# A change to a kernel

A Trainium2 kernel in raw Bass. Each change is traced through the code before it is run; then its result is given, and at the end why.

## The inputs

From the reference program:

~~~python
D_MODEL = 1024
BATCH = 1
SEQ = 256
DEPTH = 2
GDN_HEADS = 4
GDN_DK = 128
GDN_DV = 128
CONV_WIDTH = 4
GDN_CHUNK = 64
ATT_HEADS = 4
ATT_DH = 128
IDX_HEADS = 4
IDX_DH = 64
TOPK_MAX = 256
Q_BLOCK = 128
GLA_HEADS = 4
GLA_DK = D_MODEL // 2 // GLA_HEADS
GLA_DV = D_MODEL // GLA_HEADS
GLA_RANK = 16
GLA_TAU = 16.0
GLA_CHUNK = 64
N_GROUPS = 4
EXPERTS_PER_GROUP = 8
N_EXPERTS = N_GROUPS * EXPERTS_PER_GROUP
TOP_K_EXPERTS = 2
D_EXPERT = 512
MOE_BLOCK = 128
ROPE_THETA = 10000.0
EPS = 1e-6
GDN_QK = GDN_HEADS * GDN_DK
GDN_V = GDN_HEADS * GDN_DV
ATT_W = ATT_HEADS * ATT_DH
EVEN_SPLITS = [GDN_QK, GDN_QK, GDN_V, GDN_V, GDN_HEADS, GDN_HEADS,
               ATT_W, ATT_W, ATT_W, IDX_HEADS * IDX_DH, IDX_DH, IDX_HEADS]
EVEN_IN = int(sum(EVEN_SPLITS))
EVEN_MIX = GDN_V + ATT_W
ODD_SPLITS = [GLA_HEADS * GLA_DK, GLA_HEADS * GLA_DK, GLA_HEADS * GLA_DV,
              GLA_HEADS * GLA_DV, GLA_RANK]
ODD_IN = int(sum(ODD_SPLITS))
ODD_MIX = GLA_HEADS * GLA_DV
def setup_inputs(seed=0):
    out = dict(first_inputs(seed))
    for name, value in second_inputs(seed + 1).items():
        if name != "x":
            out[name + "_2"] = value
    return out
def setup_inputs(seed=0):
    import zlib
    import numpy as np
    out = dict(_drawn_inputs(seed))
    spreads = {}
    factors = {'norm_mix': 2.814,
     'gdn_dt_bias': 8.0,
     'gdn_out_norm': 6.363,
     'gla_b_gate2': 3.718,
     'gla_out_norm': 8.0,
     'router_group_b': 8.0,
     'router_exp_b': 5.638,
     'b_gate_2': 8.0,
     'b_forget_2': 64.0,
     'mla_q_norm_2': 8.0,
     'mla_kv_norm_2': 8.0,
     'conv_b_2': 5.904,
     'conv_ln_g_2': 7.117,
     'conv_ln_b_2': 8.0,
     'b_router_group_2': 8.0,
     'b_router_expert_2': 7.271}
    for name, (base, spread) in spreads.items():
        noise = np.random.default_rng([zlib.crc32(name.encode()), seed]).standard_normal(out[name].shape)
        drawn = base * np.exp(spread * noise) if base else spread * noise
        out[name] = jnp.asarray(drawn.astype(out[name].dtype))
    for name, factor in factors.items():
        out[name] = (out[name] * factor).astype(out[name].dtype)
    return out
~~~

## The kernel

This version passes the check below. Parts that the changes do not touch are left out, as marked.

~~~python
from contextlib import ExitStack
import concourse.bass as bass
import concourse.mybir as mybir
import numpy as np
ALU = mybir.AluOpType
ACT = mybir.ActivationFunctionType
F32 = mybir.dt.float32
I32 = mybir.dt.int32
U32 = mybir.dt.uint32
AX = mybir.AxisListType
P = 128
D = 1024
KD = D // P
S = 256
NT = S // P
H = 4
CH = 64
NCH = S // CH
# ... lines 19 to 23 left out
NR = 6
SLOT = 4096
# ... lines 26 to 30 left out
QA, KA, VA, ZA, BA, QB, KB, VB, QI, KI, WI = 0, 512, 1024, 1536, 2048, 2056, 2568, 3080, 3592, 3848, 3912
MIX2 = dict(cq=0, ckv=256, kr=384, sbq=416, sbv=928, conv=1184, fxq=1696, fxv=2208, ff=2464, gate=2468)
def constant_columns():
# ... lines 34 to 39 left out
    def rotation(half, heads, width, first=0):
        r = np.zeros((P, P))
        for h in range(heads):
            for j in range(half):
                a, b = first + h * width + j, first + h * width + half + j
# ... lines 45 to 56 left out
    c = {
# ... lines 58 to 68 left out
        "blk16": ((i[:, None] // 16) == (i[None, :] // 16)) * 1.0,
        "off16": ((i[:, None] // 16) != (i[None, :] // 16)) * 1.0,
# ... lines 71 to 76 stand in the diff
        "slots": np.broadcast_to(np.arange(1, CAP + 1), (P, CAP)),
        "iota": np.broadcast_to(np.arange(E), (P, E)),
        "inv": inv,
        "small": np.broadcast_to(np.array([1e-6, 1e-5, 1.0, np.log(128.0 ** -0.5), 0.0]), (P, 5)),
# ... lines 81 to 84 left out
def rows(v):
    return np.broadcast_to(np.asarray(v).reshape(1, -1), (P, np.asarray(v).size))
# ... lines 87 to 91 left out
def parameter_columns(a):
    c = {"c": cols(a["c"][0]), "final": cols(a["final_norm"])}
    for l in range(2):
        c[f"ada_b{l}"] = cols(a["ada_b"][l])
        c[f"norm_mix{l}"] = cols(a["norm_mix"][l])
        c[f"norm_ffn{l}"] = cols(a["norm_ffn"][l])
        c[f"rw{l}"] = router_columns(a["router_group_w"][l], a["router_exp_w"][l].transpose(1, 0, 2).reshape(D, E))
# ... lines 99 to 117 left out
class Engine:
# ... lines 119 to 124 left out
    def skip(self, name, n=1):
        base, k = self.seen.setdefault(name, (0, 0))
        self.seen[name] = (base, k + n)
    def due(self, name, n=1):
        if self.loops:
            assert name in self.loops[-1][0] or n == 0, f"{name} in a loop"
        self.skip(name, n)
        return self.value(name)
    def enter(self, i, per, start=0):
        saved = {}
        for name, k in per.items():
# ... lines 136 to 138 left out
        self.loops.append((per, saved))
    def leave(self, passes):
        per, saved = self.loops.pop()
        for name, k in per.items():
            assert self.seen[name][1] == k, (name, self.seen[name][1], k)
            base, n = saved[name]
# ... lines 145 to 151 stand in the diff
gates_ready gate_pre cums_ready cums_read decay_pre decay_ready qk_ready qkn_ready
mats_ready scales_ready tri_ready tri_read kv_ready kv_read
# ... lines 154 to 161 left out
stored
""".split()
# ... lines 164 to 170 stand in the diff
        for m in range(4):
            for n in ("step", "column", "row", "loaded", "up", "silu", "hid", "used"):
                sems[f"over_{n}{m}"] = ctx.enter_context(nc.semaphore(f"over_{n}{m}"))
        for s in range(NR):
            sems[f"slot{s}"] = ctx.enter_context(nc.semaphore(f"slot{s}"))
        def view(at, *dims):
            n = int(np.prod(dims))
            assert 0 <= at and at + n <= slab_words, (at, dims, slab_words)
            v = slab[:, at:at + n]
            if len(dims) == 2:
                v = v.rearrange("p (a b) -> p a b", a=dims[0])
            if len(dims) == 3:
                v = v.rearrange("p (a b c) -> p a b c", a=dims[0], b=dims[1])
            return v
        ring = view(0, NR, SLOT)
        VEC = NR * SLOT
        vec = view(VEC, vec_w)
        XO = VEC + vec_w
# ... lines 189 to 192 left out
        AO = HO + KD * S + 2 * S
        AEND = slab_words
        def v(name, *dims):
            at, n = vec_at[name]
            return view(VEC + at, *(dims or (n,)))
# ... lines 198 to 209 left out
        def over(ap, *dims):
            return ap.unsqueeze(1).broadcast_to([ap.shape[0], *dims, ap.shape[-1]])
        def along(ap, n):
            return ap.unsqueeze(len(ap.shape)).broadcast_to([*ap.shape, n])
        mm = nc.tensor.matmul
        V, A, G = nc.vector, nc.scalar, nc.gpsimd
# ... lines 216 to 218 left out
        def sl(s, k, at=0, n=None):
            w = SLOT // k
            return ring[:, s, :].rearrange("p (k n) -> p k n", k=k)[:, :, at:at + (n or w)]
        def fill_cols(w, c0, n, extra=()):
            def f(s):
                r = [(sl(s, KD, 0, n), kxn(w, c0, n))]
                at = n
                for c, m in extra:
                    r.append((sl(s, KD, at, m), kxn(w, c, m)))
                    at += m
                return r
            return f
        def ada_fills(l):
            return [fill_cols(a["ada_w"][l], 512 * j, 512) for j in range(12)]
# ... lines 233 to 241 stand in the diff
        def moe1_fills(l, i):
            def up(w, e):
                return lambda s: [(sl(s, KD), a[w][l, e].rearrange("(k p) n -> p k n", p=P))]
            def down(e):
                return lambda s: [(sl(s, 4), a["exp_w2"][l, e].rearrange("(k p) n -> p k n", p=P))]
            return [up(w, 2 * i + j) for w in ("exp_w1", "exp_w3") for j in range(2)] + [down(2 * i + j) for j in range(2)]
        def moe2_fills(l, i):
            def gate_up(e):
                def f(s):
                    return [(sl(s, KD, 256 * j, 256), a[w][l, e].rearrange("(k p) n -> p k n", p=P))
                            for j, w in enumerate(("w_exp_gate_2", "w_exp_up_2"))]
                return f
            def down(e):
                def f(s):
                    return [(sl(s, 4)[:, 2 * j:2 * j + 2, :],
# ... lines 257 to 259 left out
        def mix2_fills(l):
# ... lines 261 to 265 left out
            def gate(dc):
                def f(s):
                    return [(sl(s, KD)[:, :, 128 * n:128 * n + 128], kxn(w, MIX2["gate"] + n * D + dc * P, P))
                            for n in range(4)]
                return f
            def branch(j):
                def f(s):
                    return [(sl(s, 4)[:, 2 * i:2 * i + 2, :],
                             a["w_branch_2"][l, 2 * j + i].rearrange("(k p) n -> p k n", p=P)) for i in range(2)]
                return f
            return [fill_cols(w, 0, 416, ((MIX2["ff"], 4),)), fill_cols(w, MIX2["sbq"], 512),
                    fill_cols(w, MIX2["sbv"], 256, ((MIX2["fxv"], 256),)), fill_cols(w, MIX2["conv"], 512),
# ... lines 278 to 285 stand in the diff
        MOE2_FREE = [1, 1, 2, 3, 3, 4]
        UNITS = {1: 3, 2: 4}
        PASSES = {1: E // 2, 2: E // 4}
# ... lines 289 to 291 left out
        def _(sp):
            sp.dma_start(xT, a["xT"].rearrange("(k p) n -> p k n", p=P)).then_inc(sems["inputs_in"], 16)
            at = [0, 0, [None] * NR]
            def fill(f, free):
                s = at[0] % NR
                if at[2][s] is not None:
                    sp.wait_ge(sems["unit_done"], at[2][s])
                for dst, src in f(s):
                    sp.dma_start(dst, src).then_inc(sems[f"slot{s}"], 16)
                at[2][s] = free
                at[0] += 1
            def phase(fills, free, units):
                for f, u in zip(fills, free):
                    fill(f, at[1] + u)
                at[1] += units
            def experts(l, kind, pass_fills, free):
                first, units, passes = at[1], UNITS[kind], PASSES[kind]
                for f, u in zip(pass_fills(l, 0), free):
                    fill(f, first + u)
                with sp.Fori(1, passes) as i:
                    for j, f in enumerate(pass_fills(l, i)):
                        s = (at[0] + j) % NR
                        sp.wait_ge(sems["unit_done"], (i - 1) * units + (first + free[j]))
                        for dst, src in f(s):
                            sp.dma_start(dst, src).then_inc(sems[f"slot{s}"], 16)
                at[1] = first + passes * units
# ... lines 318 to 325 stand in the diff
                experts(l, 1, moe1_fills, MOE1_FREE)
            for l in range(2):
                phase(mix2_fills(l), MIX2_FREE, MIX2_UNITS)
                experts(l, 2, moe2_fills, MOE2_FREE)
            sp.wait_ge(sems["x_ready"], 7)
            sp.dma_start(out.rearrange("(k p) n -> p k n", p=P), xT).then_inc(sems["stored"], 16)
            sp.wait_ge(sems["stored"], 16)
        PER = AO
        modc = view(PER, 48)
# ... lines 335 to 342 stand in the diff
            q.e.wait_ge(sems[f"slot{s}"], q.due(f"slot{s}", 16 * dmas))
            return s
        def accumulate(out_ap, pairs):
            for n, (lhs, rhs) in enumerate(pairs):
                ins = mm(out_ap, lhs, rhs, start=(n == 0), stop=(n == len(pairs) - 1), skip_group_check=True)
            return ins
        class Units:
            def __init__(self, q):
                self.q, self.n = q, 0
            def bank(self):
                if self.n >= 4:
                    q = self.q
                    q.e.wait_ge(sems["lin_read"], q.due("lin_read"))
                self.n += 1
                return (self.n - 1) % 4
            def end(self):
                q = self.q
                q.e.wait_ge(sems["lin_read"], q.due("lin_read", min(4, self.n)))
        def pe_features(u, s, src, c0, n=2, k=KD):
            b = u.bank()
            for j in range(n):
                ins = accumulate(psum[:, b, S * j:S * j + S],
                                 [(sl(s, k)[:, i, c0 + P * j:c0 + P * j + P], src[:, i, :]) for i in range(k)])
            ins.then_inc(sems["unit_done"], 1)
        def pe_tokens(u, s, src, c0, n, tile, k=KD):
            b = u.bank()
            accumulate(psum[:, b, 0:n], [(src[:, i, P * tile:P * tile + P], sl(s, k)[:, i, c0:c0 + n])
                                         for i in range(k)]).then_inc(sems["unit_done"], 1)
        def act_unit(q, b, dst, func=ACT.Copy, n=512, shape=None, **kw):
            q.e.wait_ge(sems["unit_done"], q.due("unit_done"))
# ... lines 373 to 375 left out
            return A.activation(dst, src, func, **kw).then_inc(sems["lin_read"], 1)
        def pe_square_sum(q, sq, chunks=KD, dst=None, n=S):
            q.e.wait_ge(sems["sq_ready"], q.due("sq_ready"))
            accumulate(banks(7, 1, n) if dst is None else dst,
# ... lines 380 to 386 left out
        def act_norm(q):
            A.activation(NSQ, xT, ACT.Square).then_inc(sems["sq_ready"], 1)
            act_rstd(q, rstd[:, 0, :], banks(7, 1, S), D, EPS6).then_inc(sems["rstd_ready"], 1)
        def dve_norm(q, gain, shift, dst):
            q.e.wait_ge(sems["rstd_ready"], q.due("rstd_ready"))
            V.tensor_tensor(dst, xT, over(rstd[:, 0, :], KD), ALU.mult).then_inc(sems["dve_step"], 1)
            q.e.wait_ge(sems["dve_step"], q.due("dve_step"))
            for k in range(KD):
                if shift is None:
                    ins = V.tensor_scalar(dst[:, k, :], dst[:, k, :], gain[:, k:k + 1], None, ALU.mult)
                else:
# ... lines 398 to 415 stand in the diff
                                   op0=ALU.add, op1=ALU.mult).then_inc(sems["dve_step"], 1)
            q.e.wait_ge(sems["dve_step"], q.due("dve_step"))
        def pe_out(q, src):
            u = Units(q)
            for j in range(2):
                s = slot(q)
                for n in range(2):
                    pe_features(u, s, src, 2 * P * n)
            q.skip("lin_read", 3)
        def dve_residual(q, gate0):
            for b in range(4):
                q.e.wait_ge(sems["unit_done"], q.due("unit_done"))
                for j in range(2):
                    k = 2 * b + j
                    ins = V.scalar_tensor_tensor(out=xT[:, k, :], in0=psum[:, b, S * j:S * j + S],
                                                 scalar=modc[:, gate0 + k:gate0 + k + 1], in1=xT[:, k, :],
                                                 op0=ALU.mult, op1=ALU.add)
                if b < 3:
                    ins.then_inc(sems["lin_read"], 1)
            q.skip("lin_read", 3)
            return ins
        class Attention:
# ... lines 438 to 452 left out
                                       op0=ALU.mult, op1=op).then_inc(sems["dve_step"], 1)
                q.e.wait_ge(sems["dve_step"], q.due("dve_step"))
# ... lines 455 to 463 left out
                V.reciprocal(self.sums[:, t, :], self.sums[:, t, :]).then_inc(sems["dve_step"], 1)
                q.e.wait_ge(sems["dve_step"], q.due("dve_step"))
# ... lines 466 to 475 left out
            def act_turned(self, q):
                q.e.wait_ge(sems["turned"], q.due("turned"))
                A.activation(self.pT, banks(4, 3, H, 3, P), ACT.Copy).then_inc(sems["turned_read"], 1)
            def pe_values(self, q, v_of, out_of):
                q.e.wait_ge(sems["turned_read"], q.due("turned_read"))
                for j in range(H):
                    h = self.order[j]
                    o = out_of(h)
                    mm(o, v_of(h, 0), self.pT[:, j, 0:2, :].rearrange("p a b -> p (a b)"), start=True, stop=False,
                       skip_group_check=True)
                    ins = mm(o[:, P:S], v_of(h, 1), self.pT[:, j, 2, :], start=False, stop=True, skip_group_check=True)
# ... lines 487 to 491 left out
        PI = 3.1415925
        pre = view(A0, 12, S + 3)
# ... lines 494 to 499 stand in the diff
        qi, ki = view(R0 + 3072, 2, S), view(R0 + 3584, S)
        cosA, sinA, cosI, sinI = (view(R0 + 3840 + S * j, S) for j in range(4))
# ... lines 502 to 508 left out
            V.tensor_copy(tab_f, tab_pos).then_inc(sems["dve_step"], 1)
            q.e.wait_ge(sems["dve_step"], q.due("dve_step"))
            for j, pos in ((0, 0), (1, 0), (2, 1)):
                V.tensor_scalar(tab_r, tab_f[:, pos, :], inv[:, j:j + 1], None, ALU.mult).then_inc(sems["dve_step"], 1)
                q.e.wait_ge(sems["dve_step"], q.due("dve_step"))
                V.tensor_scalar(tab_k, tab_r, 1.0 / TWO_PI, ROUND, ALU.mult, ALU.add).then_inc(sems["dve_step"], 1)
                q.e.wait_ge(sems["dve_step"], q.due("dve_step"))
                V.tensor_scalar(tab_k, tab_k, ROUND, None, ALU.subtract).then_inc(sems["dve_step"], 1)
                q.e.wait_ge(sems["dve_step"], q.due("dve_step"))
                V.scalar_tensor_tensor(out=tab_r, in0=tab_k, scalar=-C1, in1=tab_r, op0=ALU.mult, op1=ALU.add).then_inc(sems["dve_step"], 1)
                q.e.wait_ge(sems["dve_step"], q.due("dve_step"))
                V.scalar_tensor_tensor(out=tab_r, in0=tab_k, scalar=-C2, in1=tab_r, op0=ALU.mult, op1=ALU.add).then_inc(sems["dve_step"], 1)
                q.e.wait_ge(sems["dve_step"], q.due("dve_step"))
                V.tensor_scalar(tab_arg[:, j, 0, :], tab_r, PI, -PI, ALU.min, ALU.max)
                V.tensor_scalar(tab_r, tab_r, np.pi / 2, None, ALU.add).then_inc(sems["dve_step"], 1)
                q.e.wait_ge(sems["dve_step"], q.due("dve_step"))
                V.tensor_scalar(tab_k, tab_r, PI, -TWO_PI, ALU.is_gt, ALU.mult).then_inc(sems["dve_step"], 1)
                q.e.wait_ge(sems["dve_step"], q.due("dve_step"))
                V.tensor_tensor(tab_r, tab_r, tab_k, ALU.add).then_inc(sems["dve_step"], 1)
                q.e.wait_ge(sems["dve_step"], q.due("dve_step"))
                ins = V.tensor_scalar(tab_arg[:, j, 1, :], tab_r, PI, -PI, ALU.min, ALU.max)
                if j < 2:
                    ins.then_inc(sems["dve_step"], 1)
                    q.e.wait_ge(sems["dve_step"], q.due("dve_step"))
# ... lines 533 to 539 left out
        def pe_even_in(q):
            u = Units(q)
            q.e.wait_ge(sems["norm_ready"], q.due("norm_ready"))
            for j in range(3):
                s = slot(q)
# ... lines 545 to 552 left out
            ins.then_inc(sems["unit_done"], 1)
# ... lines 554 to 557 left out
            ins.then_inc(sems["unit_done"], 1)
# ... lines 559 to 590 left out
        def dve_conv(q):
            q.e.wait_ge(sems["lin_read"], q.due("lin_read", 6))
# ... lines 593 to 602 left out
                    ins.then_inc(sems["dve_step"], 1)
                    q.e.wait_ge(sems["dve_step"], q.due("dve_step"))
# ... lines 605 to 618 left out
        def dve_rope(q):
            q.e.wait_ge(sems["lin_read"], q.due("lin_read", 11))
# ... lines 621 to 625 left out
                V.tensor_tensor(x, x, over(c, n), ALU.mult).then_inc(sems["dve_step"], 1)
                q.e.wait_ge(sems["dve_step"], q.due("dve_step"))
                ins = V.tensor_tensor(x, x, t1[:, 0:n, :], ALU.add)
                if n > 1:
                    ins.then_inc(sems["dve_step"], 1)
                    q.e.wait_ge(sems["dve_step"], q.due("dve_step"))
# ... lines 632 to 640 left out
        def act_relu(q):
            for t in range(NT):
# ... lines 643 to 645 left out
                A.activation(relu, banks(4 + 2 * t, 2, H, S), ACT.Relu, scale=1.0).then_inc(sems["relu_ready"], 1)
        def dve_keep(q, t):
            q.e.wait_ge(sems["relu_ready"], q.due("relu_ready"))
# ... lines 649 to 651 left out
                    V.tensor_scalar(score, relu[:, n, :], w, None, ALU.mult).then_inc(sems["dve_step"], 1)
                    q.e.wait_ge(sems["dve_step"], q.due("dve_step"))
                else:
                    V.scalar_tensor_tensor(out=score, in0=relu[:, n, :], scalar=w, in1=score,
                                           op0=ALU.mult, op1=ALU.add).then_inc(sems["dve_step"], 1)
                    q.e.wait_ge(sems["dve_step"], q.due("dve_step"))
# ... lines 658 to 663 left out
                V.max(best, work).then_inc(sems["dve_step"], 1)
                q.e.wait_ge(sems["dve_step"], q.due("dve_step"))
                V.match_replace(work, best, work, TAKEN).then_inc(sems["dve_step"], 1)
                q.e.wait_ge(sems["dve_step"], q.due("dve_step"))
            V.tensor_scalar(keep[:, t, :], work, (NEG + TAKEN) / 2, OFF, ALU.is_gt, ALU.mult).then_inc(sems["dve_step"], 1)
            q.e.wait_ge(sems["dve_step"], q.due("dve_step"))
            return V.tensor_tensor(keep[:, t, :], keep[:, t, :], causal, ALU.add)
# ... lines 671 to 680 stand in the diff
            q.e.wait_ge(sems["attn_ready"], q.due("attn_ready"))
            A.activation(mix[:, 4:8, :], banks(0, 2, H, S), ACT.Copy).then_inc(sems["attn_read"], 1)
        def dve_sparse(q):
            for t in range(NT):
                dve_keep(q, t).then_inc(sems["dve_step"], 1)
                q.e.wait_ge(sems["dve_step"], q.due("dve_step"))
# ... lines 687 to 730 left out
            q.e.wait_ge(sems["dve_step"], q.due("dve_step"))
            V.scalar_tensor_tensor(out=g2, in0=g1, scalar=-1.0, in1=g1, op0=ALU.mult, op1=ALU.max).then_inc(sems["dve_step"], 1)
            q.e.wait_ge(sems["dve_step"], q.due("dve_step"))
# ... lines 734 to 743 left out
            V.tensor_tensor(g1, g1, g3, ALU.add).then_inc(sems["dve_step"], 1)
            q.e.wait_ge(sems["dve_step"], q.due("dve_step"))
# ... lines 746 to 762 left out
            V.tensor_copy(cN, psum[:, 6, 0:TH]).then_inc(sems["dve_step"], 1)
            q.e.wait_ge(sems["dve_step"], q.due("dve_step"))
# ... lines 765 to 874 left out
        def dve_inverse(q):
# ... lines 876 to 880 left out
            V.tensor_tensor(Lt, b02, blk, ALU.mult).then_inc(sems["dve_step"], 1)
            q.e.wait_ge(sems["dve_step"], q.due("dve_step"))
# ... lines 883 to 902 left out
            V.tensor_tensor(kv, kv, wide, ALU.subtract).then_inc(sems["tri_read"], 1)
            q.e.wait_ge(sems["tri_ready"], q.due("tri_ready"))
# ... lines 905 to 917 stand in the diff
                ins.then_inc(sems["dstate_ready"], 1)
                for h in range(H):
                    o = banks(4, 2, H, S)[:, h, CH * c:CH * c + CH]
                    mm(o, Sst[:, h, :], cv[:, h, CH * c:CH * c + CH], start=True, stop=False, skip_group_check=True)
# ... lines 922 to 929 stand in the diff
            q.e.wait_ge(sems["state_ready"], q.due("state_ready"))
            for c in range(NCH):
# ... lines 932 to 936 left out
                if c < NCH - 1:
# ... lines 938 to 944 left out
            q.skip("dstate_ready")
            q.skip("scan_out")
            q.skip("state_ready", NCH - 1)
        def act_delta_out(q):
            q.e.wait_ge(sems["scan_out"], q.due("scan_out", NCH))
# ... lines 950 to 961 left out
            V.tensor_tensor(mix[:, 0:H, :], banks(4, 2, H, S), nsq[:, H:, :], ALU.mult).then_inc(sems["dve_step"], 1)
            q.e.wait_ge(sems["dve_step"], q.due("dve_step"))
# ... lines 964 to 978 left out
        def act_even(q):
# ... lines 980 to 982 left out
            act_delta_norm(q)
            act_delta_norm2(q)
# ... lines 985 to 994 stand in the diff
            q.e.wait_ge(sems["attn_read"], q.due("attn_read"))
            dve_gates(q)
# ... lines 997 to 1003 left out
            dve_residual(q, 16).then_inc(sems["x_ready"], 1)
            q.e.wait_ge(sems["x_ready"], q.due("x_ready"))
        gq, gk = view(A0, H, S), view(A0 + 1024, H, S)
        gv = view(A0 + 2048, NT, D)
# ... lines 1008 to 1015 left out
        ebl = view(A0 + 17664, H * NCH)
        gsq = hT
        def pe_gla_in(q):
            u = Units(q)
            q.e.wait_ge(sems["norm_ready"], q.due("norm_ready"))
            s = slot(q)
            accumulate(psum[0:16, 5, 0:S], [(sl(s, KD)[:, k, 0:16], hT[:, k, :]) for k in range(KD)])\
                .then_inc(sems["unit_done"], 1)
            for j in range(2):
                s = slot(q)
                for n in range(2):
                    pe_features(u, s, hT, 2 * P * n)
                if j == 0:
                    q.e.wait_ge(sems["glr_ready"], q.due("glr_ready"))
# ... lines 1030 to 1032 left out
            for j in range(2):
                s = slot(q)
                for t in range(NT):
                    pe_tokens(u, s, hT, 0, 512, t)
            for j in range(2):
                s = slot(q)
# ... lines 1039 to 1041 left out
        def act_gla_in(q):
            q.e.wait_ge(sems["unit_done"], q.due("unit_done"))
            A.activation(glr[0:16, :], psum[0:16, 5, 0:S], ACT.Copy).then_inc(sems["glr_ready"], 1)
# ... lines 1045 to 1056 left out
        def dve_gla_gates(q):
# ... lines 1058 to 1061 left out
            ins.then_inc(sems["dve_step"], 1)
            q.e.wait_ge(sems["dve_step"], q.due("dve_step"))
            V.scalar_tensor_tensor(out=eq, in0=la, scalar=-1.0, in1=la, op0=ALU.mult, op1=ALU.max).then_inc(sems["gexp_pre"], 1)
            q.e.wait_ge(sems["gexp_ready"], q.due("gexp_ready"))
            V.scalar_tensor_tensor(out=ek, in0=la, scalar=0.0, in1=eq, op0=ALU.min, op1=ALU.subtract).then_inc(sems["dve_step"], 1)
            q.e.wait_ge(sems["dve_step"], q.due("dve_step"))
            for h in range(H):
                ins = V.tensor_tensor_scan(la[:, h, :], v("run"), ek[:, h, :], 0.0, ALU.mult, ALU.add)
            ins.then_inc(sems["dve_step"], 1)
            q.e.wait_ge(sems["dve_step"], q.due("dve_step"))
            c = la.rearrange("p h (c i) -> p (h c) i", i=CH)
            mid, last = c[:, :, CH // 2 - 1], c[:, :, CH - 1]
            cut = 80.0 * TAU
            V.tensor_tensor(eq.rearrange("p h (c i) -> p (h c) i", i=CH), c, along(mid, CH), ALU.subtract).then_inc(sems["dve_step"], 1)
            q.e.wait_ge(sems["dve_step"], q.due("dve_step"))
# ... lines 1077 to 1079 left out
            V.tensor_copy(ebl, last).then_inc(sems["gscan_ready"], 1)
# ... lines 1081 to 1092 left out
        def dve_gla_qk(q):
            q.e.wait_ge(sems["gexp_ready"], q.due("gexp_ready"))
            q.e.wait_ge(sems["lin_read"], q.due("lin_read", 12))
# ... lines 1096 to 1119 left out
        def pe_gla_scan(q):
            q.e.wait_ge(sems["att_read"], q.due("att_read"))
            outs = banks(4, 4, 2 * H, S)
            for c in range(NCH):
# ... lines 1124 to 1130 left out
                for h in range(H):
                    for i in range(2):
                        o = outs[:, 2 * h + i, CH * c:CH * c + CH]
                        mm(o, gS[:, h, P * i:P * i + P], eb[:, h, CH * c:CH * c + CH], start=True, stop=False, skip_group_check=True)
                        ins = mm(o, gv[:, t, S * h + P * i:S * h + P * i + P], att[:, par, t * H + h, :], start=False, stop=True,
                                 skip_group_check=True)
# ... lines 1137 to 1147 left out
        def act_gla_out(q):
            q.e.wait_ge(sems["scan_out"], q.due("scan_out", NCH))
# ... lines 1150 to 1182 left out
        def dve_gla(q):
# ... lines 1184 to 1189 left out
            dve_residual(q, 16).then_inc(sems["x_ready"], 1)
            q.e.wait_ge(sems["x_ready"], q.due("x_ready"))
# ... lines 1192 to 1220 left out
        def pe_route(q, src, rw):
# ... lines 1222 to 1232 left out
            accumulate(psum[:, 7, 192:224], [(ones, chosen[:, t, :]) for t in range(NT)]).then_inc(sems["ranks_ready"], 1)
# ... lines 1234 to 1308 left out
        def act_route(q):
# ... lines 1310 to 1314 left out
            A.activation(xN, banks(0, 4, NT, D), ACT.Copy).then_inc(sems["tokens_ready"], 1)
# ... lines 1316 to 1332 left out
        def pe_pair(q, kind, pair, first, last):
# ... lines 1334 to 1367 left out
            for half in range(2):
                for f in range(fc):
                    for e in range(2):
                        row = f if kind == 1 else 2 * e + f
                        ins = mm(psum[CAP * e:CAP * e + CAP, 2 + half, :], hidT[:, f, CAP * e:CAP * e + CAP],
                                 sl(down[e], 4)[:, row, 512 * half:512 * half + 512], start=(f == 0), stop=(f == fc - 1),
                                 skip_group_check=True)
# ... lines 1375 to 1379 left out
        def act_gathered(q):
            q.e.wait_ge(sems["gathered"], q.due("gathered"))
            A.activation(xg[:, 0:4, :], banks(2, 1, 4, P), ACT.Copy).then_inc(sems["xg_ready"], 1)
# ... lines 1383 to 1385 left out
        def act_pair(q, kind, last):
# ... lines 1387 to 1392 left out
            A.activation(hidT[:, 0:f // P, :], banks(0, 1, f // P, P), ACT.Copy).then_inc(sems["hidT_ready"], 1)
            q.e.wait_ge(sems["unit_done"], q.due("unit_done", 2 if kind == 1 else 1))
            A.activation(ysl[:, 0:512], psum[:, 2, :], ACT.Copy).then_inc(sems["results_ready"], 1)
# ... lines 1396 to 1412 left out
        def experts_of(i, g, pairs, ahead=0):
            first = 2 * (i * pairs + g + ahead)
            return slice(first, first + 2) if isinstance(first, int) else bass.ds(first, 2)
        PAIRS = {1: 1, 2: 2}
        def pe_experts(q, kind, passes):
            n = PAIRS[kind]
            per = {f"slot{(q.slot + j) % NR}": 16 * kind for j in range(NR)}
# ... lines 1420 to 1558 left out
        def pe_mix2_in(q, l):
            u = Units(q)
            q.e.wait_ge(sems["x_ready"], q.due("x_ready", 5 if l == 0 else 1))
# ... lines 1562 to 1606 left out
        def act_mix2_in(q):
# ... lines 1608 to 1611 left out
            A.activation(km[CH:96, :, :], psum[CH:96, 1, S:2 * S].unsqueeze(1).broadcast_to([32, H, S]), ACT.Copy)\
                .then_inc(sems["lin_read"], 1)
# ... lines 1614 to 1634 left out
            for j in range(2):
                q.e.wait_ge(sems["unit_done"], q.due("unit_done"))
                A.activation(qm[0:96, 2 * j:2 * j + 2, :], psum[0:96, n % 4, :].rearrange("p (a b) -> p a b", a=2), ACT.Copy)\
                    .then_inc(sems["lin_read"], 1)
                n += 1
            for j in range(2):
                q.e.wait_ge(sems["unit_done"], q.due("unit_done"))
                A.activation(km[0:CH, 2 * j:2 * j + 2, :], psum[0:CH, n % 4, :].rearrange("p (a b) -> p a b", a=2), ACT.Copy)\
                    .then_inc(sems["lin_read"], 1)
# ... lines 1644 to 1653 left out
        def dve_conv2(q, l):
            q.e.wait_ge(sems["lin_read"], q.due("lin_read", 11))
# ... lines 1656 to 1674 left out
        def pe_sums(q, src, sq, n):
            q.e.wait_ge(sems["sq_ready"], q.due("sq_ready"))
            accumulate(psum[:, 7, 0:S], [(ones, src[:, k, :]) for k in range(n)])
            accumulate(psum[:, 7, S:2 * S], [(ones, sq[:, k, :]) for k in range(n)]).then_inc(sems["moment_ready"], 1)
        def dve_variance(q, n):
            q.e.wait_ge(sems["moment_ready"], q.due("moment_ready"))
# ... lines 1681 to 1715 left out
        def dve_mla(q):
            q.e.wait_ge(sems["rot_ready"], q.due("rot_ready"))
            q.e.wait_ge(sems["lin_read"], q.due("lin_read", 5))
# ... lines 1719 to 1733 left out
        def act_branch(q, branch):
            q.e.wait_ge(sems["attn_ready"], q.due("attn_ready"))
            A.activation(ys[:, 2 * branch:2 * branch + 2, :], banks(0, 1, 2, S), ACT.Copy).then_inc(sems["attn_read"], 1)
# ... lines 1737 to 1847 left out
        def act_merge(q, l):
            b = w2("b_gate_2", l)
            for half in range(2):
                for j in range(4):
                    dc = 4 * half + j
                    for n in range(4):
# ... lines 1854 to 1857 left out
                        if n % 2 == 1:
                            ins.then_inc(sems["lin_read"], 1)
                q.skip("unit_done", 4)
            q.skip("unit_done", 4)
        def dve_merge(q):
            for half in range(2):
                q.skip("unit_done", 8)
                q.e.wait_ge(sems["lin_read"], q.due("lin_read", 8))
# ... lines 1866 to 1873 left out
            for b in range(4):
# ... lines 1875 to 1878 left out
                ins.then_inc(sems["lin_read" if b < 3 else "conv_sum"], 1)
            q.skip("lin_read", 3)
# ... lines 1881 to 1905 left out
        def dve_mix2(q, l):
            q.skip("unit_done", 16)
# ... lines 1908 to 1918 left out
        def _(pe):
            q = Engine(pe)
# ... lines 1921 to 1929 stand in the diff
                pe_square_sum(q, NSQ)
                pe_moe(q, l, hT, 1)
# ... lines 1932 to 1937 left out
        def _(act):
            q = Engine(act)
            act.dma_start(vec, a["vec"]).then_inc(sems["inputs_in"], 16)
            for j, n in enumerate(("positions", "positions_2")):
                act.dma_start(tab_pos[:, j, :], a[n].broadcast_to([P, S])).then_inc(sems["inputs_in"], 16)
            q.e.wait_ge(sems["inputs_in"], q.due("inputs_in", 64))
# ... lines 1944 to 1953 stand in the diff
                    act_gla(q)
                q.e.wait_ge(sems["x_ready"], q.due("x_ready"))
                act_norm(q)
                act_moe(q, l, 1)
            q.e.wait_ge(sems["x_ready"], q.due("x_ready"))
# ... lines 1959 to 1964 left out
        @block.vector
        def _(dve):
# ... lines 1967 to 1972 stand in the diff
                dve_norm(q, coef, modc[:, 0:8], hT).then_inc(sems["norm_ready"], 1)
                if l == 0:
# ... lines 1975 to 1981 left out
                dve_norm(q, coef, modc[:, 24:32], hT).then_inc(sems["norm_ready"], 1)
                dve_moe(q, l, 1)
                dve_moe_add(q).then_inc(sems["x_ready"], 1)
                q.e.wait_ge(sems["x_ready"], q.due("x_ready"))
            dve_norm(q, v("final"), None, xT).then_inc(sems["x_ready"], 1)
            q.e.wait_ge(sems["x_ready"], q.due("x_ready"))
            for l in range(2):
# ... lines 1989 to 1992 left out
                dve_ln(q, w2("ln2_g_2", l), w2("ln2_b_2", l)).then_inc(sems["x_ready"], 1)
                q.e.wait_ge(sems["x_ready"], q.due("x_ready"))
# ... lines 1995 to 2000 left out
BIG = ["ada_w", "even_w_in", "even_w_out", "gla_w_in", "gla_w_out", "exp_w1", "exp_w3", "exp_w2", "w_in_2", "mla_w_uq_2",
# ... lines 2002 to 2020 left out
~~~

## The check

Each version is built for the chip and then run in the instruction-level simulator with its race detector on. The run must end, and the outputs must be finite and agree with the reference within bounds. A version can fail by a data race, a semaphore race, a deadlock, NaN or inf, wrong values, a read of memory that it has not written, or a refusal by the build. The simulator fills memory that was never written with NaN and refuses most reads of bytes that still belong to an earlier tile.

## Change 1, to the kernel above

~~~diff
--- before.py
+++ after.py
@@ -71,6 +71,7 @@
         "causal": causal.reshape(NT, P, S).transpose(1, 0, 2),
         "strict": np.concatenate([strict[0:P], strict[P:, P:]], 1),
         "half": half,
+        "quarters": (i % 32 == 0) * 1.0,
         "zeros": np.zeros((P, P)),
         "par": np.stack([i < CH, i >= CH], 1) * 1.0,
         "run": np.broadcast_to((np.arange(S) % CH != 0) * 1.0, (P, S)),
@@ -145,7 +146,7 @@
             self.seen[name] = (base, n + passes * k)
 SIGNALS = """
 dve_step act_step pe_step pool_step
-inputs_in moment_ready glr_ready x_ready unit_done lin_read silu_c mod_ready
+inputs_in moment_ready glr_ready x_ready unit_done lin_read silu_c mod_ready ada_copied ada_columns ada_read
 sq_ready sum_ready rstd_ready norm_ready
 table_arg table_ready conv_done conv_silu rot_ready rope_ready dots_ready relu_ready keep_ready
 logits_ready max_ready exp_ready probs_ready turned turned_read attn_ready attn_read
@@ -164,7 +165,7 @@
 def build(nc, a, vec_at, vec_w, out):
     ctx = ExitStack()
     with ctx:
-        slab_words = NR * SLOT + vec_w + 2 * KD * S + 2 * S + 18400
+        slab_words = NR * SLOT + vec_w + 2 * KD * S + 2 * S + 18450
         slab = ctx.enter_context(nc.sbuf_tensor("slab", [P, slab_words], F32))
         psum = ctx.enter_context(nc.psum_tensor("psum", [P, 8, 512], F32))
         sems = {n: ctx.enter_context(nc.semaphore(n)) for n in SIGNALS}
@@ -233,9 +234,10 @@
         def out_fills(w):
             return [fill_cols(w, 512 * j, 512) for j in range(2)]
         even_w = a["even_w_in"][0]
-        even_fills = [fill_cols(even_w, QA, 512), fill_cols(even_w, KA, 512), fill_cols(even_w, VA, 512),
+        even_in_fills = [fill_cols(even_w, QA, 512), fill_cols(even_w, KA, 512), fill_cols(even_w, VA, 512),
                       fill_cols(even_w, QI, 324, ((BA, 8),)), fill_cols(even_w, QB, 512), fill_cols(even_w, KB, 512),
-                      fill_cols(even_w, VB, 512), fill_cols(even_w, ZA, 512)] + out_fills(a["even_w_out"][0])
+                      fill_cols(even_w, VB, 512), fill_cols(even_w, ZA, 512)]
+        even_fills = even_in_fills + ada_fills(1) + out_fills(a["even_w_out"][0])
         gla_w = a["gla_w_in"][0]
         gla_fills = [fill_cols(gla_w, 3072, 16)] + [fill_cols(gla_w, 512 * j, 512) for j in range(6)] \
             + out_fills(a["gla_w_out"][0])
@@ -278,8 +280,8 @@
                     fill_cols(w, MIX2["fxq"], 512), ukv] + [gate(dc) for dc in range(4)] + [branch(0), branch(1)] \
                 + [gate(dc) for dc in range(4, KD)] + out_fills(a["w_o_2"][l])
         ADA_FREE = [j + 1 for j in range(12)]
-        EVEN_FREE = [2, 4, 6, 9, 11, 13, 15, 17, 19, 21]
-        EVEN_UNITS = 21
+        EVEN_FREE = [2, 4, 6, 9, 11, 13, 15, 17] + [18 + j for j in range(12)] + [31, 33]
+        EVEN_UNITS = 33
         GLA_FREE = [1, 3, 5, 7, 9, 11, 13, 15, 17]
         GLA_UNITS = 17
         MOE1_FREE = [1, 1, 2, 2, 3, 3]
@@ -318,8 +320,8 @@
                 for j in range(6):
                     at[2][(at[0] + j) % NR] = at[1] - units + free[j]
             for l in range(2):
-                phase(ada_fills(l), ADA_FREE, 12)
                 if l == 0:
+                    phase(ada_fills(0), ADA_FREE, 12)
                     phase(even_fills, EVEN_FREE, EVEN_UNITS)
                 else:
                     phase(gla_fills, GLA_FREE, GLA_UNITS)
@@ -335,8 +337,11 @@
         coef = view(PER + 48, KD)
         silc = view(PER + 56, KD)
         s12 = view(PER + 64, NT, 12)
-        rstd = view(PER + 96, 2, S)
-        A0 = PER + 96 + 2 * S
+        mod_raw = view(PER + 96, 48)
+        rstd = view(PER + 144, 2, S)
+        A0 = PER + 144 + 2 * S
+        ADA_EARLY = 4
+        ADA = 6 * D // 512
         def slot(q, dmas=1):
             s = q.slot % NR
             q.slot += 1
@@ -398,18 +403,44 @@
                     ins = V.tensor_scalar(dst[:, k, :], dst[:, k, :], gain[:, k:k + 1], shift[:, k:k + 1],
                                           ALU.mult, ALU.add)
             return ins
-        def pe_ada(q, l):
-            if l == 0:
-                q.e.wait_ge(sems["silu_c"], q.due("silu_c"))
-            for j in range(12):
-                s = slot(q)
-                for n in range(4):
-                    ins = accumulate(psum[:, 0, 4 * j + n:4 * j + n + 1],
-                                     [(sl(s, KD)[:, k, P * n:P * n + P], silc[:, k:k + 1]) for k in range(KD)])
-                ins.then_inc(sems["unit_done"], 1)
+        def pe_ada_rows(q, bank):
+            s = slot(q)
+            for r in range(KD // 4):
+                for g in range(4):
+                    k = 4 * r + g
+                    ins = mm(psum[32 * g:32 * g + 32, bank, :], silc[:, k:k + 1].broadcast_to([P, 32]), sl(s, KD)[:, k, :],
+                             start=(r == 0), stop=(r == KD // 4 - 1), skip_group_check=True)
+            ins.then_inc(sems["unit_done"], 1)
+        def pe_ada_columns(q, j, bank):
+            q.e.wait_ge(sems["ada_copied"], q.due("ada_copied"))
+            for n in range(4):
+                ins = mm(psum[:, bank, n:n + 1], ada_rows[:, j % 2, P * n:P * n + P], v("quarters"), start=True, stop=True)
+            ins.then_inc(sems["ada_columns"], 1)
+        def act_ada_rows(q, j, bank):
+            q.e.wait_ge(sems["unit_done"], q.due("unit_done"))
+            A.activation(ada_rows[:, j % 2, :], psum[:, bank, :], ACT.Copy).then_inc(sems["ada_copied"], 1)
+        def act_ada_columns(q, j, bank):
+            q.e.wait_ge(sems["ada_columns"], q.due("ada_columns"))
+            A.activation(mod_raw[:, 4 * j:4 * j + 4], psum[:, bank, 0:4], ACT.Copy)\
+                .then_inc(sems["ada_read" if j < ADA - 1 else "mod_ready"], 1)
+        def pe_ada(q, first, last, b):
+            for j in range(first, last + 1):
+                if j < last:
+                    if j >= first + 2:
+                        q.e.wait_ge(sems["ada_read"], q.due("ada_read"))
+                    pe_ada_rows(q, b + j % 2)
+                if j > first:
+                    pe_ada_columns(q, j - 1, b + (j - 1) % 2)
+            q.skip("ada_read", min(2, last - first) - (last == ADA))
+        def act_ada(q, first, last, b):
+            for j in range(first, last + 1):
+                if j < last:
+                    act_ada_rows(q, j, b + j % 2)
+                if j > first:
+                    act_ada_columns(q, j - 1, b + (j - 1) % 2)
         def dve_ada(q, l):
-            q.e.wait_ge(sems["unit_done"], q.due("unit_done", 12))
-            V.tensor_tensor(modc, psum[:, 0, 0:48], v(f"ada_b{l}"), ALU.add).then_inc(sems["dve_step"], 1)
+            q.e.wait_ge(sems["mod_ready"], q.due("mod_ready"))
+            V.tensor_tensor(modc, mod_raw, v(f"ada_b{l}"), ALU.add).then_inc(sems["dve_step"], 1)
             q.e.wait_ge(sems["dve_step"], q.due("dve_step"))
         def dve_coef(q, half, gain):
             V.scalar_tensor_tensor(out=coef, in0=modc[:, 24 * half + 8:24 * half + 16], scalar=1.0, in1=gain,
@@ -494,6 +525,7 @@
         cv = view(A0 + 3108, 12, S)
         zs = view(A0 + 6180, H, S)
         mix = view(A0 + 7204, KD, S)
+        ada_rows = view(A0 + 7204, 2, 512)
         R0 = A0 + 9252
         qb, kb = view(R0, H, S), view(R0 + 1024, H, S)
         vb = view(R0 + 2048, NT, 512)
@@ -671,10 +703,13 @@
         def pe_sparse(q):
             pe_dots(q)
             sa.pe_logits(q, lambda j, t: (qb[:, j, P * t:P * t + P], kb[:, j, :]))
+            q.e.wait_ge(sems["relu_ready"], q.due("relu_ready", 2))
+            pe_ada(q, 0, ADA_EARLY, 4)
             sa.pe_turn(q)
             sa.pe_values(q, lambda h, t: vb[:, t, P * h:P * h + P], lambda h: banks(0, 2, H, S)[:, h, :])
         def act_sparse(q):
             act_relu(q)
+            act_ada(q, 0, ADA_EARLY, 4)
             for t in range(NT):
                 sa.act_exp(q, t)
             sa.act_turned(q)
@@ -905,13 +940,18 @@
             V.tensor_tensor(kv, kv, wide, ALU.add).then_inc(sems["tri_read"], 1)
             q.e.wait_ge(sems["tri_ready"], q.due("tri_ready"))
             V.tensor_copy(wT, b02).then_inc(sems["tri_read"], 1)
+        def ada_of_chunk(c):
+            per = (ADA - ADA_EARLY) // NCH
+            return ADA_EARLY + per * c, ADA_EARLY + per * c + per
         def pe_delta_scan(q):
             q.e.wait_ge(sems["state_ready"], q.due("state_ready"))
             for c in range(NCH):
                 t, par = c // 2, c % 2
+                first, last = ada_of_chunk(c)
                 for h in range(H):
                     ins = mm(psum[:, 0, P * h:P * h + P], wT[:, t * H + h, :], Sst[:, h, :], start=True, stop=True)
                 ins.then_inc(sems["wstate_ready"], 1)
+                pe_ada_rows(q, 2)
                 q.e.wait_ge(sems["vnew_ready"], q.due("vnew_ready"))
                 for h in range(H):
                     ins = mm(psum[:, 1, P * h:P * h + P], kd[:, par, t * H + h, :], vnew[:, h, :], start=True, stop=True)
@@ -922,8 +962,21 @@
                     ins = mm(o, vnew[:, h, :], decT[:, t * H + h, CH * par:CH * par + CH], start=False, stop=True,
                              skip_group_check=True)
                 ins.then_inc(sems["scan_out"], 1)
+                pe_ada_rows(q, 3)
+                pe_ada_columns(q, first, 2)
+                pe_ada_columns(q, first + 1, 3)
                 if c < NCH - 1:
+                    q.e.wait_ge(sems["ada_read"], q.due("ada_read", 2))
                     q.e.wait_ge(sems["state_ready"], q.due("state_ready"))
+            q.e.wait_ge(sems["ada_read"], q.due("ada_read"))
+            q.e.wait_ge(sems["mod_ready"], q.due("mod_ready", 2))
+        def act_delta_ada(q):
+            for c in range(NCH):
+                first, last = ada_of_chunk(c)
+                for j in range(first, last):
+                    act_ada_rows(q, j, 2 + j - first)
+                for j in range(first, last):
+                    act_ada_columns(q, j, 2 + j - first)
         def dve_delta_scan(q):
             V.memset(vnew, 0.0)
             V.memset(Sst, 0.0).then_inc(sems["state_ready"], 1)
@@ -985,10 +1038,11 @@
             act_gates(q)
             act_decay(q)
             act_mats(q)
+            act_delta_ada(q)
             act_delta_out(q)
             q.skip("unit_done", 4)
         def dve_even(q):
-            q.skip("unit_done", 17)
+            q.skip("unit_done", 17 + ADA)
             dve_conv(q)
             dve_rope(q)
             dve_sparse(q)
@@ -1921,9 +1975,11 @@
             q.slot = 0
             q.e.wait_ge(sems["inputs_in"], q.due("inputs_in", 64))
             for l in range(2):
-                pe_ada(q, l)
                 pe_square_sum(q, NSQ)
                 if l == 0:
+                    q.e.wait_ge(sems["silu_c"], q.due("silu_c"))
+                    pe_ada(q, 0, ADA, 0)
+                    q.e.wait_ge(sems["mod_ready"], q.due("mod_ready"))
                     pe_even(q)
                 else:
                     pe_gla(q)
@@ -1944,10 +2000,11 @@
             A.activation(silc, v("c"), ACT.Silu).then_inc(sems["silu_c"], 1)
             act_tables(q)
             for l in range(2):
-                q.skip("unit_done", 12)
                 if l > 0:
                     q.e.wait_ge(sems["x_ready"], q.due("x_ready"))
                 act_norm(q)
+                if l == 0:
+                    act_ada(q, 0, ADA, 0)
                 if l == 0:
                     act_even(q)
                 else:
@@ -1967,6 +2024,7 @@
             q = Engine(dve)
             q.e.wait_ge(sems["inputs_in"], q.due("inputs_in", 64))
             dve_tables(q)
+            q.skip("unit_done", ADA)
             for l in range(2):
                 dve_ada(q, l)
                 dve_coef(q, 0, v(f"norm_mix{l}"))
~~~

### Trace

1. Hunks in order.
- The constant `quarters` is added to vec, 1 where `i % 32 == 0`.
- Semaphores `ada_copied`, `ada_columns` and `ada_read` are added; `mod_ready` was already listed.
- The slab's constant term grows by 50 words.
- `even_fills` becomes 8 input fills, 12 `ada_fills(1)`, then 2 output fills. `EVEN_FREE` and `EVEN_UNITS` go to 33, and SP fills ada only for layer 0 as its own phase.
- `mod_raw` (48 words) is inserted at PER + 96, so `rstd` and `A0` move by 48.
- `pe_ada` is rewritten and `act_ada` is added: rows, copy, columns, copy. `dve_ada` waits `mod_ready`.
- `ada_rows` aliases the first 1024 words of `mix`.
- `pe_sparse`/`act_sparse` run ada columns 0..3 of layer 1 in banks 4 and 5. `pe_delta_scan`/`act_delta_ada` run 4..11 in banks 2 and 3.
- The main PE, ACT and DVE programs have their skips and waits adjusted.

2. Is the arithmetic of the new product right? `pe_ada_rows` writes `psum[32 * g:32 * g + 32, bank, :]` with k = 4r + g, r = 0, 1. Each quadrant g gets one `start` and one accumulation, giving the partial sum of k = g and g + 4 on 32 equal rows. The Trainium skill's PSUM page states that `first_mm` clears only the written quadrants of the bank, so the four open groups do not disturb each other. `pe_ada_columns` multiplies a 128-column slice of the copied rows by `v("quarters")`, adding partitions 0, 32, 64 and 96. Column 4j + n receives outputs 512j + 128n onward, the layout the old code had.

3. Are the operands legal? Output starts 0/32/64/96 are the four column-tile starts that the TensorE page allows. All four tiles contract over 128 rows, so they share one row tile and may share a bank. N is 512 fp32, one bank. The stationary operand is a zero-step broadcast along the free dimension. Nothing here is refused.

4. Space: `ebl` ends at A0 + 17680, which is AO + 656 + 17680 = AO + 18336, under 18450. The other printed views move by 48 with 50 words added. `vec_w` is not printed, so the total cannot be formed; the growth is 51 words.

5. First ada, `pe_ada(q, 0, 12, 0)`. j=0 issues rows in bank 0. j=1 issues rows in bank 1, then columns(0) after `ada_copied` 1. j=2 waits `ada_read` 1, then rows in bank 0. ACT runs rows 0, rows 1, columns 0, rows 2, columns 1. ACT's rows 2 overwrites `ada_rows[:, 0, :]` only after its wait on `ada_columns` 1, so PE has read it. PE waits `ada_read` 10 times (j = 2..11) and skips `min(2, 12) - 1` = 1, giving 11. ACT increments `ada_read` for j = 0..10, also 11, and `mod_ready` once at j = 11. The counts agree.

6. After it, the main PE program has `q.e.wait_ge(sems["mod_ready"], q.due("mod_ready"))`. PE's record of `mod_ready` goes 0 to 1, the wait is for 1, and ACT's j = 11 copy supplies it. DVE's `dve_ada(q, 0)` also waits for 1.

7. Early layer-1 part in `pe_sparse`: banks 4 and 5 were read by `act_relu` at t = 0, and `q.due("relu_ready", 2)` on PE comes first. PE waits `ada_read` 12 and 13 and skips to 15; ACT supplies four, reaching 15. The last two column reads are not waited for directly. `pe_turn` reuses banks 4 to 6; its own wait is not printed, but the probabilities it turns derive from `act_exp`, which ACT issues after `act_ada`. DVE read `mod_raw` in `dve_ada(q, 0)` before `norm_ready`, which PE needs before `pe_even_in`, so rewriting `mod_raw` is ordered.

8. Do the `unit_done` counts and slots follow? Layer 0 has 12 + 17 + 12 + 4 = 45. SP frees 18..29 for ada, then 31 and 33, matching two units per output slot. DVE skips 12, then 17 + 12, then takes 4 in the residual. ACT consumes 12, then its 17 even units, then 4 and 8, and skips 4. DVE's `lin_read` dues of 6 and 11 cover all 17 even units before sparse, consistent with the eight input fills being used before ada.

9. Scan, chunk c = 0: `ada_of_chunk(0)` is (4, 6). Rows go to banks 2 and 3, then columns 4 and 5; PE waits `ada_read` 17. c = 1 (6, 8) waits 19, c = 2 (8, 10) waits 21. For c = 3 (10, 12), column 10 gives `ada_read` 22 and column 11 gives `mod_ready`. The closing `q.due("ada_read")` is 22. The `ada_rows` halves are again reused only after both `ada_columns` waits.

10. Last line of the scan: `q.e.wait_ge(sems["mod_ready"], q.due("mod_ready", 2))`. Is the second argument a target or an increment? `due` calls `self.skip(name, n)`, which stores `(base, k + n)`, and returns the value. It is an increment, as `q.due("lin_read", 6)` followed by `q.due("lin_read", 11)` for 17 units confirms. PE's record was already 1 from step 6, so this wait is for 3.

11. Who can supply 3? The printed increment of `mod_ready` is in `act_ada_columns`, taken only when `j` is 11. That happens once in the first `act_ada` and once in `act_delta_ada` at c = 3. The total is 2. The old printed code used `unit_done` and `dve_step` here, and DVE's own dues of 1 and then 2 also assume two increments in all. PE therefore waits for 3 when the semaphore can reach only 2.

12. Consequence: PE stops before `pe_out`, so the residual's `unit_done` never comes, `x_ready` is not raised, and ACT and SP wait behind it. No schedule avoids this.

13. Remaining place: `ada_rows` over `mix[:, 0:4, :]`. Sparse writes `mix[:, 4:8, :]`, disjoint. The delta output writes `mix[:, 0:H, :]` after ACT's output norm, which follows `act_delta_ada` on ACT. Closed by that order; hidden scratch views cannot be judged.

14. Weighing: arithmetic, banks and the other counters hold on the printed lines. The one certain fault is PE's `mod_ready` wait for 3 against 2 increments, met at the end of the delta scan in layer 0 on every schedule. The forecast is a hang.

Verdict before the run: it deadlocks (chance of passing: 4 in 100).

### Result

The version deadlocked.

~~~text
DeadlockException: Deadlock detected!
simulate(): machine quiescent with 28 timeline(s) still parked — deadlock:
  core 0 I-125: parked on SemWait { wait: SyncWait { sync_type: semaphore, id: 108, ant_name: Some("unit_done"), wait_mode: sem_ge_imm, wait_value: Some(43), wait_reg: None }, receive_overhead_ns: 0 }
  core 0 I-1501: parked on SemWait { wait: SyncWait { sync_type: semaphore, id: 111, ant_name: Some("mod_ready"), wait_mode: sem_ge_imm, wait_value: Some(3), wait_reg: None }, receive_overhead_ns: 12 }
  core 0 I-5868: parked on SemWait { wait: SyncWait { sync_type: semaphore, id: 116, ant_name: Some("sum_ready"), wait_mode: sem_ge_imm, wait_value: Some(3), wait_reg: None }, receive_overhead_ns: 8 }
  core 0 I-6909: parked on SemWait { wait: SyncWait { sync_type: semaphore, id: 117, ant_name: Some("rstd_ready"), wait_mode: sem_ge_imm, wait_value: Some(3), wait_reg: None }, receive_overhead_ns: 7 }
[cut]
~~~

## Trying a fix

Steps 10 and 11 found it: I-1501, on PE, is parked at `mod_ready` 3, which only two increments feed. The waits for `unit_done` 43, `sum_ready` 3 and `rstd_ready` 3 follow from PE's stop. The message is cut. Only this due overcounts.

~~~diff
--- before.py
+++ after.py
@@ -970,5 +970,5 @@
                     q.e.wait_ge(sems["state_ready"], q.due("state_ready"))
             q.e.wait_ge(sems["ada_read"], q.due("ada_read"))
-            q.e.wait_ge(sems["mod_ready"], q.due("mod_ready", 2))
+            q.e.wait_ge(sems["mod_ready"], q.due("mod_ready"))
         def act_delta_ada(q):
             for c in range(NCH):
~~~

PE's record goes from 1 to 2, and ACT supplies 2 with its copy of column 11, so the wait can pass and still covers that last read of bank 3. `ada_read` closes at 22 on both sides, and `dve_ada(q, 1)` also waits for 2. The risk is a race or wrong value after the scan that the deadlock hid, above all where layer 1 uses the new columns; the printed counts show none, so a pass is likely. Chance of passing: 88 in 100.

The patched version passed the check.

The run confirms the arithmetic and shows no second fault behind the deadlock; the patched version was not run on a chip. The patch cures the fault and gives up no overlap. One attribution rests on left-out lines: that `sum_ready` 3 and `rstd_ready` 3 follow from PE's stop is likely. Deleting the earlier `mod_ready` wait after `pe_ada(q, 0, ADA, 0)` would also mend the count (not run). PE would not need that wait to protect the column reads before `pe_even_in`, which waits for `norm_ready`, raised after DVE's wait.

## Why change 1 failed

The rule that decides comes from the code: `due` adds its argument to the engine's record, so at each wait the engine's sum of dues and skips may not exceed the increments that the semaphore can get while that wait has not passed. Before the change the printed ada lines kept to it without `mod_ready`: `dve_ada` waited for 12 counts of `unit_done`, which `pe_ada` itself raised.

A chip would hang too: by the code the semaphore never reaches 3, and the Trainium skill's page on debugging hangs names an unsatisfiable semaphore wait as a cause (not run).

The trace in hindsight. The forecast was right, by the right cause; steps 10 and 11 decided it. Step 12 is off in one place: "`x_ready` is not raised, and ACT and SP wait behind it". SP waits on `unit_done` 43, and no parked timeline in the printed part of the message waits on `x_ready`; ACT likely stops earlier, on `sum_ready` 3. The other counts recount correctly: `ada_read` 11, 15 and 22, and `unit_done` 45. The patched version's pass settles steps 2, 7 and 9 for the simulator: the quadrant sums, the reuse of banks 4 and 5, and the scan's `ada_read` waits. Steps 7 and 13 leaned on left-out lines for `pe_turn`'s wait and for the scratch views.

To carry over. When a change adds waits on a semaphore through a helper that keeps a running count, work out whether its argument is an increment or a target, and compare each engine's target at each wait with the increments that can arrive while that wait has not passed.
